# Layer 1 branch gates and merge moved to a token-major layout with 512-column weight blocks, with matching changes to PSUM banks, pools, step order and weight layout

A Trainium2 kernel in Tile, reviewed for correctness before it was run.

## The reference

~~~python
import math
import jax, jax.numpy as jnp
from jax import lax
import numpy as np
D_MODEL = 1024
BATCH = 1
SEQ = 256
DEPTH = 2
GRID_W = 64
CTX_LEN = 256
MIX = 256
N_BRANCH = 4
RET_HEADS = 4
RET_HEAD_DIM = MIX // RET_HEADS
CHUNK = 128
POOL_WINDOWS = (2, 4, 8, 16)
POOL_GROUP = MIX // len(POOL_WINDOWS)
FFT_GROUPS = 4
FFT_GROUP_DIM = MIX // FFT_GROUPS
D_FF = -(-8 * D_MODEL // (3 * 256)) * 256
IN_WIDTH = 9 * MIX + N_BRANCH * D_MODEL
ROPE_BASE = 10000.0
EPS = 1e-6
kernel_name = 'hybrid_retention_conv_fourier_pool_dit_block'
def rmsnorm(x, g):
    xf = x.astype(jnp.float32)
    y = xf * lax.rsqrt(jnp.mean(xf * xf, axis=-1, keepdims=True) + EPS)
    return (y * g.astype(jnp.float32)).astype(x.dtype)
def rope_1d(x, pos):
    half = x.shape[-1] // 2
    freqs = ROPE_BASE ** (-jnp.arange(half, dtype=jnp.float32) / half)
    ang = pos[:, None] * freqs[None, :]
    cos, sin = jnp.cos(ang), jnp.sin(ang)
    x1, x2 = x[..., :half], x[..., half:]
    return jnp.concatenate([x1 * cos - x2 * sin, x1 * sin + x2 * cos], axis=-1)
def rope_2d(x, rows, cols):
    half = x.shape[-1] // 2
    return jnp.concatenate([rope_1d(x[..., :half], rows), rope_1d(x[..., half:], cols)], axis=-1)
def heads(t):
    b, n, _ = t.shape
    return t.reshape(b, n, RET_HEADS, RET_HEAD_DIM).transpose(0, 2, 1, 3).astype(jnp.float32)
def retention_direction(q, k, v, log_g, s0, strict):
    b, h, n, dk = q.shape
    dv = v.shape[-1]
    nc = n // CHUNK
    idx = jnp.arange(CHUNK, dtype=jnp.float32)
    diff = idx[:, None] - idx[None, :]
    mask = (diff > 0) if strict else (diff >= 0)
    intra = jnp.where(mask[None], jnp.exp(log_g[:, None, None] * jnp.maximum(diff, 0.0)[None]), 0.0)
    q_decay = jnp.exp(log_g[:, None] * (idx + 1.0)[None])[None, :, :, None]
    k_decay = jnp.exp(log_g[:, None] * (CHUNK - 1.0 - idx)[None])[None, :, :, None]
    chunk_decay = jnp.exp(log_g * CHUNK)[None, :, None, None]
    def to_chunks(t):
        return jnp.moveaxis(t.reshape(b, h, nc, CHUNK, t.shape[-1]), 2, 0)
    def step(state, inp):
        qc, kc, vc = inp
        scores = jnp.einsum('bhid,bhjd->bhij', qc, kc) * intra[None]
        out = (jnp.einsum('bhij,bhjv->bhiv', scores, vc)
               + jnp.einsum('bhid,bhdv->bhiv', qc, state) * q_decay)
        state = state * chunk_decay + jnp.einsum('bhjd,bhjv->bhdv', kc * k_decay, vc)
        return state, out
    state, ys = lax.scan(step, s0, (to_chunks(q), to_chunks(k), to_chunks(v)))
    return jnp.moveaxis(ys, 0, 2).reshape(b, h, n, dv), state
def bidirectional_retention(q, k, v, log_g, s_fwd0, s_bwd0):
    y_f, s_f = retention_direction(q, k, v, log_g[0], s_fwd0, False)
    flip = lambda t: t[:, :, ::-1]
    y_b, s_b = retention_direction(flip(q), flip(k), flip(v), log_g[1], s_bwd0, True)
    return y_f + flip(y_b), s_f, s_b
def retention_output(y, g):
    mu = jnp.mean(y, axis=-1, keepdims=True)
    var = jnp.mean(jnp.square(y - mu), axis=-1, keepdims=True)
    y = (y - mu) * lax.rsqrt(var + EPS)
    b, h, n, d = y.shape
    y = y.transpose(0, 2, 1, 3).reshape(b, n, h * d)
    return (y * jax.nn.silu(g.astype(jnp.float32))).astype(g.dtype)
def short_conv(p, conv_w):
    bg, cg, xv = p[..., 4 * MIX:5 * MIX], p[..., 5 * MIX:6 * MIX], p[..., 6 * MIX:7 * MIX]
    u = jnp.pad(cg * xv, ((0, 0), (1, 1), (0, 0)))
    conv = u[:, :-2] * conv_w[0] + u[:, 1:-1] * conv_w[1] + u[:, 2:] * conv_w[2]
    return bg * conv
def fourier_mix(u):
    b, n, _ = u.shape
    z = jnp.fft.fft2(u.astype(jnp.float32).reshape(b, n, FFT_GROUPS, FFT_GROUP_DIM), axes=(1, 3), norm='ortho')
    return jnp.real(z).reshape(b, n, MIX).astype(u.dtype)
def multiscale_pool(u, pool_w, pool_scale):
    b, n, _ = u.shape
    uf = u.astype(jnp.float32)
    csum = jnp.concatenate([jnp.zeros((b, 1, MIX), jnp.float32), jnp.cumsum(uf, axis=1)], axis=1)
    t = jnp.arange(n)
    outs = []
    for gi, w in enumerate(POOL_WINDOWS):
        lo = jnp.clip(t - w // 2, 0, n)
        hi = jnp.clip(t - w // 2 + w, 0, n)
        sl = slice(gi * POOL_GROUP, (gi + 1) * POOL_GROUP)
        cs = csum[:, :, sl]
        mean = (cs[:, hi] - cs[:, lo]) / (hi - lo).astype(jnp.float32)[None, :, None]
        outs.append(mean - uf[:, :, sl])
    pooled = jnp.stack(outs, axis=2)
    mixed = jnp.einsum('bngi,gio->bngo', pooled, pool_w.astype(jnp.float32)).reshape(b, n, MIX)
    return (mixed * pool_scale.astype(jnp.float32)).astype(u.dtype)
def mixer_output(p, ret_y, conv_w, pool_w, pool_scale, w_branch, w_o):
    branches = (retention_output(ret_y, p[..., 3 * MIX:4 * MIX]),
                short_conv(p, conv_w),
                fourier_mix(p[..., 7 * MIX:8 * MIX]),
                multiscale_pool(p[..., 8 * MIX:9 * MIX], pool_w, pool_scale))
    gates = jax.nn.sigmoid(p[..., 9 * MIX:])
    merged = 0.0
    for i, br in enumerate(branches):
        merged = merged + gates[..., i * D_MODEL:(i + 1) * D_MODEL] * (br @ w_branch[i])
    return merged @ w_o
def swiglu(h, w_up, w_down):
    a, u = jnp.split(h @ w_up, 2, axis=-1)
    return (jax.nn.silu(a) * u) @ w_down
def setup_inputs(seed: int = 0) -> dict:
    key = jax.random.key(seed)
    ks = jax.random.split(key, 16)
    nrm = lambda k, shape, s: jax.random.normal(k, shape, jnp.float32) * s
    base_decay = jnp.asarray(np.log(2.0 ** (5 + np.arange(RET_HEADS)) - 1.0).astype(np.float32))
    return {
        'x': nrm(ks[0], (BATCH, SEQ, D_MODEL), 1.0),
        'c': nrm(ks[1], (BATCH, D_MODEL), 1.0),
        'ctx': nrm(ks[2], (BATCH, CTX_LEN, D_MODEL), 1.0),
        'c_ctx': nrm(ks[3], (D_MODEL,), 1.0),
        'w_mod': nrm(ks[4], (DEPTH, D_MODEL, 6 * D_MODEL), 0.5 * D_MODEL ** -0.5),
        'b_mod': nrm(ks[5], (DEPTH, 6 * D_MODEL), 0.02),
        'norm_g': 1.0 + nrm(ks[6], (DEPTH, 4, D_MODEL), 0.02),
        'w_in': nrm(ks[7], (DEPTH, D_MODEL, IN_WIDTH), D_MODEL ** -0.5),
        'ret_decay': base_decay[None, None, :] + nrm(ks[8], (DEPTH, 2, RET_HEADS), 0.1),
        'conv_w': nrm(ks[9], (DEPTH, 3, MIX), 3 ** -0.5),
        'pool_w': nrm(ks[10], (DEPTH, len(POOL_WINDOWS), POOL_GROUP, POOL_GROUP), POOL_GROUP ** -0.5),
        'pool_scale': 1.0 + nrm(ks[11], (DEPTH, MIX), 0.02),
        'w_branch': nrm(ks[12], (DEPTH, N_BRANCH, MIX, D_MODEL), MIX ** -0.5),
        'w_o': nrm(ks[13], (DEPTH, D_MODEL, D_MODEL), D_MODEL ** -0.5),
        'ffn_w_up': nrm(ks[14], (DEPTH, D_MODEL, 2 * D_FF), D_MODEL ** -0.5),
        'ffn_w_down': nrm(ks[15], (DEPTH, D_FF, D_MODEL), D_FF ** -0.5),
    }
def reference(x, c, ctx, c_ctx, w_mod, b_mod, norm_g, w_in, ret_decay, conv_w, pool_w,
              pool_scale, w_branch, w_o, ffn_w_up, ffn_w_down):
    n = x.shape[1]
    ROWS = n // GRID_W
    rows = jnp.repeat(jnp.arange(ROWS, dtype=jnp.float32), GRID_W)
    cols = jnp.tile(jnp.arange(GRID_W, dtype=jnp.float32), ROWS)
    silu_c = jax.nn.silu(c)
    silu_cc = jax.nn.silu(c_ctx)
    scale_q = RET_HEAD_DIM ** -0.5
    for l in range(DEPTH):
        need_ctx = l < DEPTH - 1
        mod_l = (silu_c @ w_mod[l] + b_mod[l])[:, None, :]
        mod_c = (silu_cc @ w_mod[l] + b_mod[l])[None, None, :]
        sh1, sc1, g1, sh2, sc2, g2 = jnp.split(mod_l, 6, axis=-1)
        csh1, csc1, cg1, csh2, csc2, cg2 = jnp.split(mod_c, 6, axis=-1)
        h_lat = rmsnorm(x, norm_g[l, 0]) * (1.0 + sc1) + sh1
        h_ctx = rmsnorm(ctx, norm_g[l, 0]) * (1.0 + csc1) + csh1
        p_lat = h_lat @ w_in[l]
        p_ctx = h_ctx @ w_in[l]
        log_g = jax.nn.log_sigmoid(ret_decay[l].astype(jnp.float32))
        q_l = rope_2d(heads(p_lat[..., 0:MIX]) * scale_q, rows, cols)
        k_l = rope_2d(heads(p_lat[..., MIX:2 * MIX]), rows, cols)
        v_l = heads(p_lat[..., 2 * MIX:3 * MIX])
        q_c = heads(p_ctx[..., 0:MIX]) * scale_q
        k_c = heads(p_ctx[..., MIX:2 * MIX])
        v_c = heads(p_ctx[..., 2 * MIX:3 * MIX])
        s0 = jnp.zeros((x.shape[0], RET_HEADS, RET_HEAD_DIM, RET_HEAD_DIM), jnp.float32)
        y_c, s_f, s_b = bidirectional_retention(q_c, k_c, v_c, log_g, s0, s0)
        y_l, _, _ = bidirectional_retention(q_l, k_l, v_l, log_g, s_f, s_b)
        mix_lat = mixer_output(p_lat, y_l, conv_w[l], pool_w[l], pool_scale[l], w_branch[l], w_o[l])
        x = x + g1 * rmsnorm(mix_lat, norm_g[l, 1])
        h = rmsnorm(x, norm_g[l, 2]) * (1.0 + sc2) + sh2
        x = x + g2 * rmsnorm(swiglu(h, ffn_w_up[l], ffn_w_down[l]), norm_g[l, 3])
        if need_ctx:
            mix_ctx = mixer_output(p_ctx, y_c, conv_w[l], pool_w[l], pool_scale[l], w_branch[l], w_o[l])
            ctx = ctx + cg1 * rmsnorm(mix_ctx, norm_g[l, 1])
            hc = rmsnorm(ctx, norm_g[l, 2]) * (1.0 + csc2) + csh2
            ctx = ctx + cg2 * rmsnorm(swiglu(hc, ffn_w_up[l], ffn_w_down[l]), norm_g[l, 3])
    return x
_drawn_inputs = setup_inputs
def setup_inputs(seed=0):
    import zlib
    import numpy as np
    out = dict(_drawn_inputs(seed))
    spreads = {}
    factors = {}
    for name, (base, spread) in spreads.items():
        noise = np.random.default_rng([zlib.crc32(name.encode()), seed]).standard_normal(out[name].shape)
        drawn = base * np.exp(spread * noise) if base else spread * noise
        out[name] = __import__('jax').numpy.asarray(drawn.astype(out[name].dtype))
    for name, factor in factors.items():
        out[name] = (out[name] * factor).astype(out[name].dtype)
    return out
~~~

## The kernel before

This version passed the check below.

Parts that the change does not touch are left out, as marked.

~~~python
from contextlib import ExitStack
from functools import partial
import concourse.bass as bass
import concourse.tile as tile
from concourse import mybir
from concourse._compat import with_exitstack
F32 = mybir.dt.float32
F32R = mybir.dt.float32r
BF16 = mybir.dt.bfloat16
AF = mybir.ActivationFunctionType
ALU = mybir.AluOpType
AX = mybir.AxisListType
PSUM = bass.MemoryType.PSUM
DRAM = bass.MemoryType.DRAM
P = 128
D = 1024
KC = D // P
SEQ = 256
MIX = 256
HEADS = 4
DH = 64
NBR = 4
DFF = 2816
NF = DFF // P
DEPTH = 2
EPS = 1e-6
LOG2E = 1.4426950408889634
VROW = 528
PIECE = 33
NK = SEQ // 2 + 1
Q, K, V, G, BG, CG, XV, FU, PU, GATE = 0, 2, 4, 6, 8, 10, 12, 14, 16, 18
KEEP = 4
KEEPS = (4, 4, 4, 4)
AH = (3, 2, 2)
WARM = (2, 0.5, 0, 1)
WARM1 = 40
SOON = 12
class Block:
    def __init__(self, src, name, n=1024, split=True, tag=None):
        self.src, self.name, self.n, self.split = src, name, n, split
        self.tag = tag or ("raw" if split else "mraw")
        self.raw = self.hi = self.lo = self.at = None
        self.done = False
class Step:
    def __init__(self, blocks, fn, free=None, tick=True, ahead=2, lag=False):
        self.blocks, self.fn, self.tick, self.ahead, self.lag = blocks, fn, tick, ahead, lag
        self.free = blocks if free is None else free
class Weights:
    RAW, RING = 2, 4
# ... lines 50 to 68 left out
    def _load(self, b):
# ... lines 70 to 74 left out
        b.raw = self.rawp.tile([P, n], F32, tag=b.tag, name=f"raw_{b.name}")[:, : b.n]
# ... lines 76 to 78 left out
    def _split(self, b):
        if b.nth >= self.RING and not self.cutting[b.nth - self.RING].done:
            return False
        b.hi = self.ring.tile([P, 1280], F32R, tag="hi", name=f"hi_{b.name}")[:, : b.n]
        b.lo = self.ring.tile([P, 1280], F32R, tag="lo", name=f"lo_{b.name}")[:, : b.n]
# ... lines 84 to 88 left out
    def flush(self, n=RING):
        while self.lows and n:
            b, n = self.lows.pop(0), n - 1
            self.nc.vector.tensor_tensor(b.lo, b.raw, b.hi.bitcast(F32), op=ALU.subtract)
    def pump(self, step, blocks, ahead, lag):
        if ahead < 0:
            return
# ... lines 96 to 138 left out
def kernel_body(ctx: ExitStack, tc: tile.TileContext, a: dict, out: bass.AP):
    ctx.enter_context(tc.manual_schedule())
    nc = tc.nc
    def pool(name, bufs=1, stack=ctx, **kw):
        return stack.enter_context(tc.tile_pool(name=name, bufs=bufs, reuse_waits="tile", **kw))
# ... lines 144 to 152 left out
    def bank(tag, name, shape=None, keep=False):
# ... lines 154 to 156 left out
        t = psum.tile([P, 512], F32, tag=f"bank{i}", name=name)
# ... lines 158 to 170 left out
    def load(pl, shape, src, name, eng=None, **kw):
        t = pl.tile(shape, F32, name=name, **kw)
        (eng or nc.sync).dma_start(t, src)
        return t
    def split(hi, lo, src):
        nc.scalar.activation(hi, src, AF.Copy)
        nc.vector.tensor_tensor(lo, src, hi.bitcast(F32), op=ALU.subtract)
    def mm3s(todo, last):
        for n, (i, j) in enumerate(((0, 0), (0, 1), (1, 0))):
            for m, (ps, st, mv) in enumerate(todo):
                nc.tensor.matmul(ps, lhsT=st[i], rhs=mv[j], start=False, stop=last and n == 2 and m == len(todo) - 1)
    def mm3(ps, st, mv, first, last):
        nc.tensor.matmul(ps, lhsT=st[0], rhs=mv[0], start=first, stop=False)
        nc.tensor.matmul(ps, lhsT=st[0], rhs=mv[1], start=False, stop=False)
        nc.tensor.matmul(ps, lhsT=st[1], rhs=mv[0], start=False, stop=last)
    sides = []
    def tick(n=2):
        for g in sides[:n]:
            sides.remove(g)
# ... lines 190 to 199 left out
    mhalf = cst.tile([P, 4], F32, name="mhalf")
    nc.vector.memset(mhalf, -0.5)
    two = dec.tile([P, 2 * PIECE], F32, name="two")
    nc.vector.memset(two, 2.0)
    cs = cst.tile([P, KC, 32], F32, name="cs")
    nc.vector.memset(cs, 0.0)
    csig = cst.tile([P, 2, KC], F32, name="csig")
# ... lines 207 to 210 left out
    chan = cst.tile([P, DEPTH, 2, 4], F32, name="chan")
    bsel = cst.tile([P, 2], F32, name="bsel")
    e12 = dec.tile([P, 2, 2 * PIECE], F32, name="e12")
    kexp = dec.tile([P, 2, 2], F32, name="kexp")
# ... lines 215 to 219 left out
    gscr = dram.tile([DEPTH, 2, 2, D], F32, name="gscr")
# ... lines 221 to 235 left out
    def mod_tiles(l, g):
        return [cst.tile([P, 2, KC], F32, name=f"{n}{l}{g}") for n in ("am", "sh")]
# ... lines 238 to 249 left out
    def cond_rows():
        src = {}
        def one():
            for s in range(2):
                src[s] = right["g"].tile([P, D], F32, tag="grow", name=f"crw{s}")
                row = a["c_row"][s : s + 1, :]
                nc.sync.dma_start(src[s], bass.AP(row.tensor, row.offset, [[0, P], [1, D]]))
        def two():
            for s in range(2):
                crow[s] = right["g"].tile([P, D], F32, tag="big", name=f"crow{s}")
# ... lines 260 to 264 left out
    def rowed(l, kind, i, out, ns):
        b = Block(a["w_modt"][l, kind, i], f"mod{l}{kind}{i}", split=False)
        def fn():
            for s in range(ns):
                junk = md.tile([P, D], BF16, tag="rows", name="mjunk")
# ... lines 270 to 288 left out
    def gate_steps_of(l, which, ns):
        acc = []
        def out():
            if not acc:
                acc.append(sm.tile([P, 2, KC], F32, tag="gacc", name=f"gacc{l}{which}", bufs=2))
# ... lines 294 to 302 left out
    def gate_row(pl, l, which, s):
        t = pl.tile([P, D], F32, tag="grow", name=f"grow{l}{which}{s}", bufs=2)
# ... lines 305 to 307 left out
    vscr = [dram.tile([DEPTH * HEADS, VROW], F32, name=f"vscr{i}") for i in range(2)]
    kdec = cst.tile([P, DEPTH, 2, 2, HEADS], F32, name="kdec")
    def decays():
        n = 18
        t = lambda name: dec.tile([P, n], F32, name=name)
# ... lines 313 to 332 left out
        y = dec.tile([P, 2 * PIECE], F32, name="dy")
        nc.vector.tensor_scalar(y, e12[:, 0, :], lg[:, 0:1], None, op0=ALU.mult)
        nc.vector.scalar_tensor_tensor(y, e12[:, 1, :], lg[:, 1:2], y, op0=ALU.mult, op1=ALU.add)
        ky = dec.tile([P, DEPTH, 2, 2, HEADS], F32, name="dky")
# ... lines 337 to 343 left out
        v = dec.tile([P, 2 * PIECE], F32, name="dv")
# ... lines 345 to 353 left out
    def square(src, acc):
        junk = sm.tile([P, 512], BF16, tag="junk", name="junk", bufs=1)
        nc.scalar.activation(junk, src, AF.Square, scale=1.0 / 32.0, accum_out=acc)
    def rstd2(ss):
        ms = sm.tile([P, 1], F32, tag="ms", name="ms")
        nc.vector.tensor_scalar(ms, ss[:, 0:1], ss[:, 1:2], EPS, op0=ALU.add, op1=ALU.add)
        r = sm.tile([P, 1], F32, tag="rs", name="rs")
        nc.gpsimd.tensor_tensor(r, ms, mhalf[:, 0:1], op=ALU.pow)
        return r
    def pair(name):
        return sm.tile([P, 2], F32, tag="ss", name=name, bufs=6)
# ... lines 365 to 375 left out
    def modulate(todo, s, am, sh, h, end):
        sl = slice(s * SEQ, (s + 1) * SEQ)
        fs = []
        for n, (k, src) in enumerate(todo):
            f = sm.tile([P, SEQ], F32, tag="hf", name="hf", bufs=4)
# ... lines 381 to 392 left out
    def new_h(T, name):
        return [
            [hp.tile([P, T], F32R, tag=f"h{x}{k}", name=f"{name}{x}{k}") for k in range(KC)]
# ... lines 396 to 401 left out
    class Chain:
# ... lines 403 to 410 left out
        def one(self, t):
            acc = self.acc[t]
            self.prod[t] = right["g"].tile([P, 1024], F32, tag="big", name=f"prod{t}")
# ... lines 414 to 430 left out
        def scale_of(self, t):
            if not self.last:
                self.rs[t] = rstd2(self.ss[t])
        def two(self, t):
# ... lines 435 to 444 left out
        def turn(self, k0):
            l, which, s = self.l, self.which, self.s
            am, sh = mods[l, 1] if which == 0 else mods[l + 1, 0]
            todo = []
            for k in (k0, k0 + 1):
                pt = bank(self.ptag, f"xt{l}{which}{s}{k}")[:, :SEQ]
                for i, t in enumerate(self.ts):
                    nc.tensor.transpose(
                        pt[:, i * P : (i + 1) * P], self.prod[t][:, k * P : (k + 1) * P], ident
                    )
                todo.append((k, pt))
            modulate(todo, s, am, sh, self.hnext(), k0 == KC - 2)
        def norms(self, ts):
            if len(ts) == 1:
                (t,) = ts
                return [partial(self.one, t), lambda: (self.two(t), self.three(t)), lambda: None]
            if self.busy:
                return [partial(f, t) for f in (self.one, self.two, self.three) for t in ts]
            t, u = ts
            todo = [(self.one, t), (self.one, u), (self.add, t), (self.scale_of, t), (self.add, u)]
            todo += [(self.three, t), (self.scale_of, u), (self.three, u)]
            return [partial(f, x) for f, x in todo]
        def turns(self):
            return [partial(self.turn, k0) for k0 in range(0, KC, 2)]
    def staged(fns, wait=0):
        for _ in range(wait):
            yield
        for f in fns:
            f()
            yield
    ACC = {0: "aa", 1: "aa", 2: "bb", 3: "bm"}
    def doer(steps):
        def do(*fns):
            steps.append(Step([], lambda: [f() for f in fns], tick=False))
        return do
    def tail(steps, bl, fn, nt, chains, eager, before=None, ahead=2, keep=KEEP):
        do = doer(steps)
        m = keep - 2
        n = len(bl) - keep
        lead = 2 if before else 0
        for k, b in enumerate(bl[:lead]):
            steps.append(Step([b], partial(fn, b, k, (0, 1)), free=[], tick=False))
            do(partial(before, k))
        for k, b in enumerate(bl[:lead]):
            steps.append(Step([], partial(fn, b, k, (2, 3)), free=[b], tick=False))
            do(partial(before, lead + k))
        for k, b in enumerate(bl[:n]):
            if k < lead:
                continue
            steps.append(Step([b], partial(fn, b, k, range(nt)), tick=False))
            if before and k + lead < n:
                do(partial(before, k + lead))
        if before:
            do(*[partial(before, k) for k in range(n, len(bl))])
        passes = [(0,), (1,)] + [(2, 3)] * (nt == 4)
        for ts in passes:
            final = ts == passes[-1]
            for j, b in enumerate(bl[n:]):
                hs = [(b, 0), (b, 1)] if len(ts) > 1 or j < m else [(bl[-2], j - m), (bl[-1], j - m)]
                for t in ts:
                    run = [partial(fn, x, bl.index(x), (t,), (half,)) for x, half in hs]
                    st = Step(([b] if len(ts) > 1 or j < m else bl[-2:]) if t == 0 else [], lambda run=run: [f() for f in run], tick=t > 0)
                    st.free = [b] if t == nt - 1 and (len(ts) > 1 or j < m) else bl[-2:] if t == nt - 1 and j == keep - 1 else []
                    st.ahead, st.lag = ahead if final else 2, final and nt == 2
                    if st.lag:
                        st.ahead = 1
                    steps.append(st)
            c = chains[ts[0] // 2]
            if final and nt == 2:
                do(drain_sides, partial(c.one, 1), partial(c.three, 0))
                steps[-1].lag, steps[-1].ahead = True, 1
                do(partial(c.two, 1), partial(c.three, 1))
                steps[-1].lag = True
            elif nt == 2:
                do(lambda c=c: sides.append(staged([partial(c.one, 0), partial(c.two, 0)])))
            elif final and eager:
                todo = c.norms(ts)
                do(*todo[:2])
                do(*todo[2:-1], flush, todo[-1])
                steps[-1].ahead, steps[-1].lag = ahead + 1, True
            else:
                todo = c.norms(ts) + (c.turns() if ts[-1] % 2 else [])
                do(lambda todo=todo: sides.append(staged(todo)))
    extra = []
    def mixer(l, h, hnext, start=None):
        T = 512 if l == 0 else 256
        NS = T // SEQ
        NT = T // P
        ptag = ["b"]
        outer, early, late = ExitStack(), ExitStack(), ExitStack()
        P_ = {}
        steps = []
        def rt(tag, shape, name, bufs=1):
            n = 1
            for x in shape:
                n *= x
            return cut(P_["t"].tile([P, n], F32, tag=tag, name=name, bufs=bufs), shape)
        def ot(shape, name):
            return cut(P_["o"].tile([P, T + 32], F32, tag="o", name=name), shape)
        br, fix = [], {}
        made = []
        vt = []
        do, at = doer(steps), partial
        def begin():
            bp = pool(f"br{l}", stack=outer)
            P_["m"] = pool(f"mg{l}", 2 if l == 0 else 4, stack=outer)
            P_["t"] = pool(f"rt{l}", stack=early)
            P_["o"] = pool(f"op{l}", 5 if l == 0 else 4, stack=early)
            for i in range(NBR):
                br.append([[bp.tile([P, T], F32R, name=f"br{l}{i}{c}{x}") for c in range(2)] for x in range(2)])
            t = P_["t"]
            vt.extend(rt(f"v{s}", [2, HEADS, DH], f"v{l}{s}") for s in range(2))
            fix["kt"] = rt("kt", [2, MIX], f"kt{l}")
            fix["pw"] = t.tile([P, 2, P], F32, name=f"pw{l}")
            nc.vector.memset(fix["pw"], 0.0)
        def fixed():
            t = P_["t"]
            fix["rope"] = load(t, [P, 2, SEQ], a["c_rope"], f"rope{l}")
            fix["fcs"] = load(t, [P, 2 * P], a["c_fd"], f"fcs{l}")
            fix["fcn"] = load(t, [P, 3, NK], a["c_fn"], f"fcn{l}")
            fix["inv"] = load(t, [P, 2, SEQ], a["c_inv"], f"inv{l}")
            for c in range(2):
                for j in range(2):
                    b = slice(j * DH, (j + 1) * DH)
                    nc.sync.dma_start(fix["pw"][b, c, b], a["pool_w"][l, 2 * c + j])
        def proj(blk, name, ps=None, cols=slice(0, T)):
            if ps is None:
                ps = bank(ptag[0], name)[:, :T]
            for k in range(KC):
                sl = slice(k * P, (k + 1) * P)
                mm3(
                    ps[:, cols],
                    (blk.hi[:, sl], blk.lo[:, sl]),
                    (h[0][k][:, cols], h[1][k][:, cols]),
                    k == 0,
# ... lines 580 to 582 left out
        def center(ps, t):
            v3 = ps.rearrange("p (h d) -> p h d", d=DH)
            vm = sm.tile([P, HEADS], F32, tag="vm", name=f"vm{l}{t}")
# ... lines 586 to 594 left out
        def v_step(blks, s, tag=None):
            ps = bank(tag or ptag[0], f"vps{l}{s}", [2, MIX])
            for t in (2 * s, 2 * s + 1):
                ts = slice(t * P, (t + 1) * P)
                for k in range(KC):
                    sl = slice((k % 4) * MIX, (k % 4 + 1) * MIX)
                    w = blks[k // 4]
                    mm3(
                        ps[:, t % 2, :],
                        (h[0][k][:, ts], h[1][k][:, ts]),
                        (w.hi[:, sl], w.lo[:, sl]),
                        k == 0,
                        k == KC - 1,
# ... lines 608 to 638 left out
        def both():
# ... lines 640 to 644 left out
            made.append("ret")
        def vrow(i, hh, at, dims):
            row = vscr[i][l * HEADS + hh : l * HEADS + hh + 1, 0:1]
            return bass.AP(row.tensor, row.offset + at, dims)
        def retention(c):
# ... lines 650 to 715 left out
            def variance(s, ys):
# ... lines 717 to 721 left out
                ms = sm.tile([P, 4], F32, tag="vms", name="vms")
# ... lines 723 to 747 left out
        def fourier(blk, c):
# ... lines 749 to 758 left out
            def rest():
# ... lines 760 to 770 left out
                for s in range(NS):
# ... lines 772 to 784 left out
                    si = sm.tile([P, SEQ], F32, tag="hf", name=f"fs{s}", bufs=4)
# ... lines 786 to 799 left out
        PW = SEQ + 16
        def pooling(blk, c):
# ... lines 802 to 825 left out
            def rest():
                yield
                pm = bank("a", f"pm{l}{c}")[:, :T]
                nc.tensor.matmul(
                    pm, lhsT=fix["pw"][:, c, :], rhs=z.rearrange("p s n -> p (s n)"), start=True, stop=True
                )
                f = ot([T], "pmf")
                nc.scalar.activation(f, pm, AF.Copy, scale=chan[:, l, c, 3:4])
                split(br[3][0][c], br[3][1][c], f)
            sides.append(rest())
        r3 = lambda x: x.rearrange("p (s n) -> p s n", n=SEQ)
# ... lines 837 to 854 left out
        def conv_bg(blk, c):
            ps = proj(blk, f"bg{l}{c}")
            w = cv["w"]
            nc.vector.tensor_tensor(w, w, ps, op=ALU.mult)
            split(br[1][0][c], br[1][1][c], w)
        def w_in(cb):
            return Block(a["w_in"][l, cb], f"in{l}{cb}")
        def add(fn, cb, *args):
            b = w_in(cb)
            steps.append(Step([b], lambda: fn(b, *args)))
        def add_many(fn, bl):
            steps.append(Step(bl, lambda: fn(bl)))
        def set_tag(t):
            ptag[0] = t
        def v_blocks():
            return [Block(a["w_v"][l, i], f"v{l}{i}") for i in range(2)]
        def qkg_steps(c):
            add(rotated, K + c, False, c)
            add(rotated, Q + c, True, c)
            add(g_step, G + c, c)
        def conv_steps(c):
            add(conv_cg, CG + c, c)
            add(conv_xv, XV + c, c)
            add(conv_bg, BG + c, c)
        mg, merged = {}, {}
        acc = {}
        def gate(blk, m, i):
            while i == 2 and not {0, 1} <= set(made) or i == 0 and "ret" not in made:
                tick()
            ps = proj(blk, f"gate{l}{m}{i}")
            sg = P_["m"].tile([P, T], F32, tag="sg", name="sg", bufs=2)
            nc.scalar.activation(sg, ps, AF.Sigmoid)
            pb = bank("b", f"pb{l}{m}{i}")[:, :T]
            for c in range(2):
                sl = slice(1024 + c * P, 1024 + (c + 1) * P)
                mm3(pb, (blk.hi[:, sl], blk.lo[:, sl]), (br[i][0][c], br[i][1][c]), c == 0, c == 1)
            if m not in mg:
                mg[m] = P_["m"].tile([P, T], F32, tag="mg", name="mg")
                nc.vector.tensor_tensor(mg[m], sg, pb, op=ALU.mult)
            else:
                nc.vector.tensor_tensor(sg, sg, pb, op=ALU.mult)
                nc.vector.tensor_tensor(mg[m], mg[m], sg, op=ALU.add)
        def close_early():
            drain_sides()
            early.close()
            P_["l"] = pool(f"lt{l}", stack=late)
            extra.append(P_["l"])
            extra[:-1] = []
            if l == 0:
                decp.close()
                xp = pool("xp", side="right")
                right["g"] = pool("gp", 2, side="right")
                for t in range(4):
                    src = a["x"] if t < 2 else a["ctx"]
                    xs[t] = load(xp, [P, D], src[(t % 2) * P : (t % 2 + 1) * P, :], f"xr{t}")
        def merge(m):
            parts = [P_["l"].tile([P, T], F32R, name=f"m{x}{l}{m}") for x in ("h", "l")]
            split(*parts, mg.pop(m))
            merged[m] = parts
        lead = 2 if l == 0 else 4
        GATES = [(m, i) for i in (1, 2, 3, 0) for m in range(lead)]
        GATES += [(m, i) for m in range(lead, KC) for i in (1, 2, 3, 0)]
        NFILL = 4
        seen = {}
        def gate_steps(todo):
            for m, i in todo:
                b = Block(a["w_gate"][l, m, i], f"gt{l}{m}{i}", 1280)
                steps.append(Step([b], lambda b=b, m=m, i=i: gate(b, m, i)))
                seen[m] = seen.get(m, 0) + 1
                if seen[m] == NBR:
                    if m == 0:
                        do(close_early)
                    do(at(merge, m))
        steps.append(Step([], begin, tick=False, ahead=-1 if l == 0 else 2))
        if l == 0:
            vps, kps, qps = {}, {}, {}
            def clear():
                z = rt("rr", [SEQ], "zero").bitcast(BF16)
                nc.vector.memset(z, 0.0)
                for i in range(2):
                    vps[i], kps[i] = bank("a", f"vps{i}", [2, MIX]), bank("a", f"kps{i}")
                ends = [x for i in range(2) for x in (vps[i].rearrange("p a b -> p (a b)"), kps[i])]
                z_ = lambda ps, first: nc.tensor.matmul(ps, lhsT=z[:, :P], rhs=z, start=first, stop=False)
                for n, rounds in enumerate(WARM):
                    for i in range(int(4 * rounds)):
                        z_(ends[i % 4], n == 0 and i < 4)
                    if n == 2:
                        for i in range(2):
                            qps[i] = bank("b", f"qps{i}", keep=True)
                            z_(qps[i], True)
                    yield
            def v_part(w, quarter, s):
                todo = []
                for t in (2 * s, 2 * s + 1):
                    ps, ts = vps[s][:, t % 2, :], slice(t * P, (t + 1) * P)
                    for k in (2 * quarter, 2 * quarter + 1):
                        sl = slice(k % 4 * MIX, (k % 4 + 1) * MIX)
                        todo.append((ps, (h[0][k][:, ts], h[1][k][:, ts]), (w.hi[:, sl], w.lo[:, sl])))
                for n, (i, j) in enumerate(((0, 0), (1, 0), (0, 1))):
                    for m, (ps, st, mv) in enumerate(todo):
                        nc.tensor.matmul(ps, lhsT=st[i], rhs=mv[j], start=False, stop=quarter == 3 and n == 2 and m == 3)
                if quarter == 3:
                    for j in range(2):
                        center(vps[s][:, j, :], 2 * s + j)
            def qk_part(w, quarter, isq, c, s):
                cols, ps = slice(s * SEQ, (s + 1) * SEQ), (qps if isq else kps)[c]
                todo = []
                for k in (2 * quarter, 2 * quarter + 1):
                    sl = slice(k % 4 * MIX + c * P, k % 4 * MIX + (c + 1) * P)
                    todo.append((ps[:, cols], (w.hi[:, sl], w.lo[:, sl]), (h[0][k][:, cols], h[1][k][:, cols])))
                mm3s(todo, quarter == 3 and s == 1)
                if quarter == 3 and s == 1:
                    rotate(ps, isq, c)
            steps += start(rt, ot, v_part, qk_part, fixed, clear())
            do(keep_not)
            for c in range(2):
                add(g_step, G + c, c)
            for c in range(2):
                add(fourier, FU + c, c)
                conv_steps(c)
            for c in range(2):
                add(pooling, PU + c, c)
        else:
            do(lambda: set_tag("a"))
            do(fixed)
            for c in range(2):
                add(fourier, FU + c, c)
            for c in range(2):
                conv_steps(c)
            gate_steps(GATES[:NFILL])
            do(drain_sides, lambda: set_tag("b"))
            add_many(lambda b: [v_step(b, s) for s in range(2)], v_blocks())
            qkg_steps(0)
            qkg_steps(1)
            for c in range(2):
                add(pooling, PU + c, c)
        def wo(blk, m, ts, hs=(0, 1)):
            for t in ts:
                if t not in acc:
                    acc[t] = [bank(ACC[t][n], f"wo{l}{t}{n}") for n in range(2)]
                st = [x[:, t * P : (t + 1) * P] for x in merged[m]]
                for n in hs:
                    mm3(acc[t][n], st, (blk.hi[:, halves[n]], blk.lo[:, halves[n]]), m == 0, m == KC - 1)
        chains = [Chain(l, 0, s, acc, "ab"[s], hnext) for s in range(NS)]
        gate_steps(GATES[NFILL if l else 0 :])
        do(*[c.load for c in chains])
        bl = [Block(a["w_o"][l, m], f"wo{l}{m}") for m in range(KC)]
        tail(steps, bl, wo, NT, chains, True, ahead=AH[l], keep=KEEPS[l])
        def close():
            late.close()
            outer.close()
        return steps, close, chains
    def ffn(l, h, hnext, before, chains):
        T = 512 if l == 0 else 256
        NS = T // SEQ
        outer, early, late = ExitStack(), ExitStack(), ExitStack()
        P_ = {}
        sh_, sl_, sc_ = [], [], []
        steps = []
        do, at = doer(steps), partial
        def begin():
            P_["s"] = pool(f"s{l}", stack=outer)
            P_["t"] = pool(f"ft{l}", 2, stack=early)
        pps = {}
        def up_mm(blk, b, cols, tag, ks=range(KC)):
            if b not in pps:
                pps[b] = bank(tag, f"up{l}{b}")[:, :T]
            for k in ks:
                sl = slice(k * P, (k + 1) * P)
                mm3(
                    pps[b][:, cols],
                    (blk.hi[:, sl], blk.lo[:, sl]),
                    (h[0][k][:, cols], h[1][k][:, cols]),
                    k == 0,
# ... lines 1029 to 1031 left out
        def up_a(f):
            sg = P_["t"].tile([P, T], F32, tag="sg", name="fsg")
            nc.scalar.activation(sg, pps[f], AF.Sigmoid)
            nc.vector.tensor_tensor(sg, sg, pps[f], op=ALU.mult)
            sgs[f] = sg
        def up_u(f):
            sg, u = sgs.pop(f), pps[NF + f]
            sf = P_["t"].tile([P, SEQ], F32, tag="sf", name="sf")
            nc.vector.tensor_tensor(sf, sg[:, :SEQ], u[:, :SEQ], op=ALU.mult)
            if NS == 2:
                sc = P_["s"].tile([P, SEQ], F32, name=f"sc{f}")
                nc.vector.tensor_tensor(sc, sg[:, SEQ:], u[:, SEQ:], op=ALU.mult)
                sc_.append(sc)
            hi = P_["s"].tile([P, SEQ], F32R, name=f"shi{f}")
            lo = P_["s"].tile([P, SEQ], F32R, name=f"slo{f}")
            split(hi, lo, sf)
            sh_.append(hi)
            sl_.append(lo)
        def up_block(b):
            return Block(a["w_up"][l, b], f"up{l}{b}")
        fs = list(range(NF))
        if NS == 2:
            lat, ctx_ = slice(0, SEQ), slice(SEQ, T)
            first = [(f, b, up_block(b)) for f in fs[:2] for b in (f, NF + f)]
            turn = chains[1].turn
            for n, (f, b, blk) in enumerate(first):
                ks = range(KC) if n < 3 else range(KC // 2)
                steps.append(Step([blk], lambda blk=blk, b=b, ks=ks: up_mm(blk, b, lat, "a", ks), free=[]))
            _, b3, blk3 = first[3]
            do(at(turn, 0), lambda: up_mm(blk3, b3, lat, "a", range(KC // 2, KC)), before, begin)
# ... lines 1062 to 1069 left out
            for n, (f, b, blk) in enumerate(first):
                def fn(f=f, b=b, blk=blk, n=n):
                    if n > 1:
                        up_mm(blk, b, ctx_, None)
# ... lines 1074 to 1088 left out
        for f in fs:
            for b in (f, NF + f):
                blk = up_block(b)
                def fn(f=f, b=b, blk=blk):
                    up_mm(blk, b, slice(0, T), "b")
                    (up_a if b == f else up_u)(f)
                steps.append(Step([blk], fn))
        acc, csplit = {}, {}
        def ctx_split(k):
            hi = P_["c"].tile([P, SEQ], F32R, tag="chi", name="chi")
            lo = P_["c"].tile([P, SEQ], F32R, tag="clo", name="clo")
            split(hi, lo, sc_[k])
            csplit[k] = (hi, lo)
        def down(blk, k, ts, hs=(0, 1)):
            for t in ts:
                if t not in acc:
# ... lines 1105 to 1141 left out
    def get_h(key, T):
        def fn():
            if key not in h:
                h[key] = new_h(T, f"h{key}")
# ... lines 1146 to 1148 left out
    def begin(rt, ot, v_part, qk_part, fixed, clear):
# ... lines 1150 to 1159 left out
        def x_sums(t):
            ss = pair("ss0")
            for n in range(2):
                if t % 2:
                    junk = md.tile([P, D], BF16, tag="rows", name="xjunk")[:, :512]
# ... lines 1165 to 1171 left out
        def x_scale(t):
            for n in range(2):
# ... lines 1174 to 1176 left out
                else:
                    nc.scalar.activation(x, x, AF.Copy, scale=sc)
        def x_norm(ts, between=lambda: None):
            for t in ts:
                x_sums(t)
# ... lines 1182 to 1205 left out
        def mod_part(quarter, pair, blk):
            ps = mod_mm(quarter, pair, blk.raw)
            if pair == 3:
                rows[quarter] = md.tile([P, 512], F32, tag="rows", name="modrows")[:, :P]
# ... lines 1210 to 1217 left out
        qb = [Block(a["w_q0"][i], f"q0{i}") for i in range(2)]
        def part(fn, quarter, bl, free, *args):
            b = bl[quarter // 2]
            add(partial(fn, b, quarter, *args), blocks=[b], free=[b] if free and quarter % 2 else [])
        V_ = lambda q, s: part(v_part, q, vb, s == 1, s)
        K_ = lambda q, c, s: part(qk_part, q, kb, c * s == 1, False, c, s)
        Q_ = lambda q, c, s: part(qk_part, q, qb, c * s == 1, True, c, s)
# ... lines 1225 to 1232 left out
        raw0 = [ring.tile([P, 1280], F32R, tag=("hi", "lo")[j % 2], name=f"mod0{j}")[:, :D].bitcast(F32) for j in range(4)]
# ... lines 1234 to 1267 left out
        for q in range(4):
# ... lines 1269 to 1294 left out
            if q == 3:
                steps[-1].ahead = 2
            if q == 1:
                split_of(qb[1])
            for c in range(2):
                Q_(q, c, 1)
                if q == 3:
                    steps[-1].ahead = 2
        add(lambda: list(decay))
        return steps
    mix0, end0, ch0 = mixer(0, h0, get_h("m0", 512), begin)
    start = next(i for i, st in enumerate(mix0) if st.tick)
    steps = mix0[:start] + weave(mix0[start:], cond_rows() + gate_steps_of(0, 0, 2) + mod_steps(0, 1, 2), 21, 46)
    class Later:
# ... lines 1309 to 1316 left out
    mix1, end2, ch1 = mixer(1, Later("f0"), get_h("m1", 256))
    mix1.insert(0, Step([], end1, tick=False))
    steps += mix1
    ff1, end3 = ffn(1, Later("m1"), None, end2, ch1)
    steps += ff1
    weights = Weights(nc, rawp, ring, steps, start)
    for n, st in enumerate(steps):
        weights.pump(n, st.blocks, st.ahead, st.lag)
        st.fn()
        for b in st.free:
            b.done = True
        if st.tick:
            tick()
    drain_sides()
    end3()
def _layouts(v):
    import numpy as np
    c = np.ascontiguousarray
    d = {"x": c(v["x"][0]), "ctx": c(v["ctx"][0])}
    d["c_in"] = c(np.stack([v["c"][0].reshape(KC, P).T, v["c_ctx"].reshape(KC, P).T], 1))
    wm = v["w_mod"][0][:, : 2 * D].reshape(4, 2, P, 2, 4, 2, P)
    d["w_mod"] = c(wm.transpose(4, 0, 2, 1, 3, 5, 6)).reshape(4, 4, P, 1024)
    d["w_modt"] = c(v["w_mod"].transpose(0, 2, 1)).reshape(DEPTH, 6, KC, P, D)
    d["c_row"] = c(np.stack([v["c"][0], v["c_ctx"]]))
    d["b_col"] = c(v["b_mod"].reshape(DEPTH, 6, KC, P).transpose(3, 0, 1, 2))
    d["g_col"] = c(v["norm_g"].reshape(DEPTH, 4, KC, P).transpose(3, 0, 1, 2))
    wi = v["w_in"].reshape(DEPTH, KC, P, 50, P).transpose(0, 3, 2, 1, 4)
    d["w_in"] = c(wi).reshape(DEPTH, 50, P, 1024)
    wv = v["w_in"][:, :, 512:768].reshape(DEPTH, 2, 4, P, MIX).transpose(0, 1, 3, 2, 4)
    d["w_v"] = c(wv).reshape(DEPTH, 2, P, 1024)
    wk = v["w_in"][0][:, 256:512].reshape(2, 4, P, MIX).transpose(0, 2, 1, 3)
    d["w_k0"] = c(wk).reshape(2, P, 1024)
    wq = v["w_in"][0][:, :256].reshape(2, 4, P, MIX).transpose(0, 2, 1, 3)
    d["w_q0"] = c(wq).reshape(2, P, 1024)
    wg = d["w_in"][:, GATE:].reshape(DEPTH, NBR, KC, P, 1024).transpose(0, 2, 1, 3, 4)
    wb = v["w_branch"].reshape(DEPTH, NBR, 2, P, KC, P).transpose(0, 4, 1, 3, 2, 5)
    d["w_gate"] = np.concatenate([wg, wb.reshape(DEPTH, KC, NBR, P, 2 * P)], 4)
    d["w_in"] = c(d["w_in"][:, :GATE])
    d["w_o"] = c(v["w_o"]).reshape(DEPTH, KC, P, D)
    wu = v["ffn_w_up"].reshape(DEPTH, KC, P, 2 * NF, P).transpose(0, 3, 2, 1, 4)
    d["w_up"] = c(wu).reshape(DEPTH, 2 * NF, P, 1024)
    d["w_down"] = c(v["ffn_w_down"]).reshape(DEPTH, NF, P, D)
    chan = np.concatenate([v["conv_w"], v["pool_scale"][:, None]], 1)
    d["chan"] = c(chan.reshape(DEPTH, 4, 2, P).transpose(3, 0, 2, 1))
    d["pool_w"] = c(v["pool_w"])
    r = v["ret_decay"]
    byrow = np.repeat(r.transpose(0, 2, 1).reshape(DEPTH * HEADS, 2), 16, axis=0)
    d["ret"] = c(np.concatenate([byrow, np.repeat(r.reshape(1, 16), P, axis=0)], 1))
    return d
def _constants():
    import numpy as np
    f4 = np.float32
# ... lines 1369 to 1371 left out
    e = (p[:, None] % 16) * PIECE + np.arange(PIECE) - 256
    e = np.concatenate([e, -e], 1)
    d["c_e12"] = np.stack([np.maximum(e, 0), np.maximum(-e, 0)], 1).astype(f4)
    j = p[:, None] + P * np.arange(2)
    d["c_kexp"] = np.stack([255 - j, j], 2).astype(f4)
    freqs = (f4(10000.0) ** (-np.arange(16, dtype=f4) / f4(16))).astype(f4)
    n = np.arange(SEQ)
    pos = np.stack([n // 64, n % 64]).astype(f4)
    ang = pos[(p // 32) % 2] * freqs[p % 16][:, None]
    cos, sin = np.cos(ang).astype(f4), np.sin(ang).astype(f4)
    sin = np.where((p % 32 < 16)[:, None], -sin, sin)
    d["c_rope"] = np.stack([cos, sin], 1).astype(f4)
    k = np.arange(DH)
    ph = 2 * np.pi * ((k[:, None] * k) % DH) / DH
    fd = np.zeros((P, 2, P))
    for g in range(2):
        s = slice(g * DH, (g + 1) * DH)
        fd[s, 0, s], fd[s, 1, s] = np.cos(ph), np.sin(ph)
    d["c_fd"] = fd.reshape(P, 2 * P).astype(f4)
    ph = 2 * np.pi * ((n[:, None] * n) % SEQ) / SEQ
    ph = ph[:P, :NK]
    fn = np.stack([np.cos(ph), -np.sin(ph), np.broadcast_to((-1.0) ** np.arange(NK), (P, NK))], 1) / 128.0
    d["c_fn"] = np.ascontiguousarray(fn).astype(f4)
    inv = np.zeros((P, 2, SEQ))
    for g, w in enumerate((2, 4, 8, 16)):
# ... lines 1397 to 1400 left out
def kernel(**inputs):
# ... lines 1402 to 1407 left out
    for name, x in feed.items():
        arrays[f"in_{name}"] = x
        args[name] = nc.dram_tensor(f"in_{name}", x.shape, mybir.dt.from_np(x.dtype), kind="ExternalInput").ap()
    out = nc.dram_tensor("out_0", (SEQ, D), F32, kind="ExternalOutput").ap()
# ... lines 1412 to 1416 left out
~~~

## The change

In layer 1 there are only 256 latent tokens, so the old gate matmuls streamed just 256 columns per weight load. The change makes the activations stationary and the gate and branch weights moving. Each matmul then covers 512 output channels for one 128-token tile, with the K loop split over four weight blocks plus one branch block. The gated sums are built token-major, then transposed back on the tensor engine and split into high and low parts for `w_o`. A fourth bank joins the "b" group so that two gate accumulators and two branch products fit, and layer 0 keeps its old path.

~~~diff
--- before.py
+++ after.py
@@ -476,9 +476,9 @@
     def doer(steps):
         def do(*fns):
             steps.append(Step([], lambda: [f() for f in fns], tick=False))
         return do
-    def tail(steps, bl, fn, nt, chains, eager, before=None, ahead=2, keep=KEEP):
+    def tail(steps, bl, fn, nt, chains, eager, before=None, ahead=2, keep=KEEP, mids={}):
         do = doer(steps)
         m = keep - 2
         n = len(bl) - keep
         lead = 2 if before else 0
@@ -493,8 +493,10 @@
                 continue
             steps.append(Step([b], partial(fn, b, k, range(nt)), tick=False))
             if before and k + lead < n:
                 do(partial(before, k + lead))
+            if k in mids:
+                do(mids[k])
         if before:
             do(*[partial(before, k) for k in range(n, len(bl))])
         passes = [(0,), (1,)] + [(2, 3)] * (nt == 4)
         for ts in passes:
@@ -546,9 +548,11 @@
         vt = []
         do, at = doer(steps), partial
         def begin():
             bp = pool(f"br{l}", stack=outer)
-            P_["m"] = pool(f"mg{l}", 2 if l == 0 else 4, stack=outer)
+            P_["m"] = pool(f"mg{l}", 2, stack=outer)
+            if l:
+                banks["b"] += [banks["m"].pop()]
             P_["t"] = pool(f"rt{l}", stack=early)
             P_["o"] = pool(f"op{l}", 5 if l == 0 else 4, stack=early)
             for i in range(NBR):
                 br.append([[bp.tile([P, T], F32R, name=f"br{l}{i}{c}{x}") for c in range(2)] for x in range(2)])
@@ -878,10 +882,8 @@
             add(conv_bg, BG + c, c)
         mg, merged = {}, {}
         acc = {}
         def gate(blk, m, i):
-            while i == 2 and not {0, 1} <= set(made) or i == 0 and "ret" not in made:
-                tick()
             ps = proj(blk, f"gate{l}{m}{i}")
             sg = P_["m"].tile([P, T], F32, tag="sg", name="sg", bufs=2)
             nc.scalar.activation(sg, ps, AF.Sigmoid)
             pb = bank("b", f"pb{l}{m}{i}")[:, :T]
@@ -910,16 +912,67 @@
         def merge(m):
             parts = [P_["l"].tile([P, T], F32R, name=f"m{x}{l}{m}") for x in ("h", "l")]
             split(*parts, mg.pop(m))
             merged[m] = parts
-        lead = 2 if l == 0 else 4
+        wide, gts, mgs = 512, {}, {}
+        def gate_wide(blk, g, i, kp):
+            for t in range(NT):
+                if kp == 0:
+                    gts[t] = bank("b", f"gate{l}{g}{i}{t}")
+                ts = slice(t * P, (t + 1) * P)
+                for j in range(2):
+                    k, sl = 2 * kp + j, slice(j * wide, (j + 1) * wide)
+                    mm3(gts[t], [x[k][:, ts] for x in h], (blk.hi[:, sl], blk.lo[:, sl]), k == 0, k == KC - 1)
+                if kp == 3:
+                    sg = gts[t, "s"] = P_["m"].tile([P, wide], F32, tag="sg", name="sg")
+                    nc.scalar.activation(sg, gts[t], AF.Sigmoid)
+        def branch_wide(blk, g, i):
+            while i == 2 and not {0, 1} <= set(made) or i == 0 and "ret" not in made:
+                tick()
+            for t in range(NT):
+                pb = bank("b", f"pb{l}{g}{i}{t}")
+                ts = slice(t * P, (t + 1) * P)
+                for c in range(2):
+                    sl = slice(c * wide, (c + 1) * wide)
+                    mm3(pb, [x[c][:, ts] for x in br[i]], (blk.hi[:, sl], blk.lo[:, sl]), c == 0, c == 1)
+                sg = gts.pop((t, "s"))
+                if (g, t) not in mgs:
+                    mgs[g, t] = P_["m"].tile([P, wide], F32, tag="mg", name="mg")
+                    nc.vector.tensor_tensor(mgs[g, t], sg, pb, op=ALU.mult)
+                else:
+                    nc.vector.tensor_tensor(sg, sg, pb, op=ALU.mult)
+                    nc.vector.tensor_tensor(mgs[g, t], mgs[g, t], sg, op=ALU.add)
+        def merge_wide(g, half):
+            pt = bank("b", f"mt{l}{g}{half}", [2, T])
+            for j in range(2):
+                for t in range(NT):
+                    src = mgs[g, t][:, (2 * half + j) * P : (2 * half + j + 1) * P]
+                    nc.tensor.transpose(pt[:, j, t * P : (t + 1) * P], src, ident)
+            for j in range(2):
+                m = 4 * g + 2 * half + j
+                merged[m] = [P_["l"].tile([P, T], F32R, name=f"m{x}{l}{m}") for x in ("h", "l")]
+                split(*merged[m], pt[:, j, :])
+        ORDER = [(g, i) for g in range(2) for i in (1, 2, 3, 0)]
+        def wide_steps(todo):
+            for g, i in todo:
+                for kp in range(5):
+                    b = Block(a["w_gate1"][g, i, kp], f"gt{l}{g}{i}{kp}")
+                    if kp < 4:
+                        steps.append(Step([b], lambda b=b, g=g, i=i, kp=kp: gate_wide(b, g, i, kp)))
+                    else:
+                        steps.append(Step([b], lambda b=b, g=g, i=i: branch_wide(b, g, i)))
+                    if (g, i) == (1, 1) and kp in (1, 2):
+                        do(at(merge_wide, 0, kp - 1))
+                if (g, i) == (0, 0):
+                    do(close_early)
+        lead = 2
         GATES = [(m, i) for i in (1, 2, 3, 0) for m in range(lead)]
         GATES += [(m, i) for m in range(lead, KC) for i in (1, 2, 3, 0)]
-        NFILL = 4
+        NFILL = 1
         seen = {}
         def gate_steps(todo):
             for m, i in todo:
-                b = Block(a["w_gate"][l, m, i], f"gt{l}{m}{i}", 1280)
+                b = Block(a["w_gate"][m, i], f"gt{l}{m}{i}", 1280)
                 steps.append(Step([b], lambda b=b, m=m, i=i: gate(b, m, i)))
                 seen[m] = seen.get(m, 0) + 1
                 if seen[m] == NBR:
                     if m == 0:
@@ -980,9 +1033,9 @@
             for c in range(2):
                 add(fourier, FU + c, c)
             for c in range(2):
                 conv_steps(c)
-            gate_steps(GATES[:NFILL])
+            wide_steps(ORDER[:NFILL])
             do(drain_sides, lambda: set_tag("b"))
             add_many(lambda b: [v_step(b, s) for s in range(2)], v_blocks())
             qkg_steps(0)
             qkg_steps(1)
@@ -995,12 +1048,16 @@
                 st = [x[:, t * P : (t + 1) * P] for x in merged[m]]
                 for n in hs:
                     mm3(acc[t][n], st, (blk.hi[:, halves[n]], blk.lo[:, halves[n]]), m == 0, m == KC - 1)
         chains = [Chain(l, 0, s, acc, "ab"[s], hnext) for s in range(NS)]
-        gate_steps(GATES[NFILL if l else 0 :])
+        if l:
+            wide_steps(ORDER[NFILL:])
+        else:
+            gate_steps(GATES)
         do(*[c.load for c in chains])
         bl = [Block(a["w_o"][l, m], f"wo{l}{m}") for m in range(KC)]
-        tail(steps, bl, wo, NT, chains, True, ahead=AH[l], keep=KEEPS[l])
+        mids = {1: at(merge_wide, 1, 0), 2: at(merge_wide, 1, 1)} if l else {}
+        tail(steps, bl, wo, NT, chains, True, ahead=AH[l], keep=KEEPS[l], mids=mids)
         def close():
             late.close()
             outer.close()
         return steps, close, chains
@@ -1349,9 +1406,12 @@
     wq = v["w_in"][0][:, :256].reshape(2, 4, P, MIX).transpose(0, 2, 1, 3)
     d["w_q0"] = c(wq).reshape(2, P, 1024)
     wg = d["w_in"][:, GATE:].reshape(DEPTH, NBR, KC, P, 1024).transpose(0, 2, 1, 3, 4)
     wb = v["w_branch"].reshape(DEPTH, NBR, 2, P, KC, P).transpose(0, 4, 1, 3, 2, 5)
-    d["w_gate"] = np.concatenate([wg, wb.reshape(DEPTH, KC, NBR, P, 2 * P)], 4)
+    d["w_gate"] = np.concatenate([wg, wb.reshape(DEPTH, KC, NBR, P, 2 * P)], 4)[0]
+    w1 = np.stack([v["w_in"][1][:, GATE * P :].reshape(D, NBR, 2, 512)[:, i] for i in range(NBR)])
+    w1 = np.concatenate([w1, v["w_branch"][1].reshape(NBR, 2 * P, 2, 512)], 1).reshape(NBR, 5, 2, P, 2, 512)
+    d["w_gate1"] = c(w1.transpose(4, 0, 1, 3, 2, 5)).reshape(2, NBR, 5, P, 1024)
     d["w_in"] = c(d["w_in"][:, :GATE])
     d["w_o"] = c(v["w_o"]).reshape(DEPTH, KC, P, D)
     wu = v["ffn_w_up"].reshape(DEPTH, KC, P, 2 * NF, P).transpose(0, 3, 2, 1, 4)
     d["w_up"] = c(wu).reshape(DEPTH, 2 * NF, P, 1024)
~~~

## The check

The check is the build for the chip, then a run in the instruction-level simulator with its race detector on. The run must end, and the outputs must be finite and agree with the reference within bounds. The ways it can end:

A. it passes
B. a data race: two accesses to the same memory (SBUF, PSUM or DRAM) that nothing orders, a PSUM bank conflict among them
C. a semaphore race: a wait that different increments can meet, or an increment or clear that is not ordered with a wait and can change what the wait sees
D. deadlock or hang: instructions wait on each other for ever, whether the build finds the cycle, the simulator stops, or the run times out
E. NaN or inf turns up in an output or on the way
F. wrong values: finite, but they differ from the reference by more than the check allows
G. a read of memory that was never written or still holds another tile's data, or an access out of bounds
H. the build refuses the kernel: no space, an operand or instruction that the hardware rules do not allow, or a check of the builder such as low-precision accumulation
I. the chip stops the program with an error

## The review, before the run

**Weight layout: safe.** `w1` is (4, 1280, 2, 512), reshaped to (4, 5, 2, 128, 2, 512). The transpose `(4, 0, 1, 3, 2, 5)` gives `[g, i, kp, p, j, col]`. `gate_wide` reads k = 2·kp + j at columns `j*wide`, and block kp = 4 holds the two branch row tiles. `w_gate[...][0]` matches `a["w_gate"][m, i]`.

**Matmul shapes: safe.** lhsT is `x[k][:, ts]`, 128 tokens. The moving operand and the output are 512 fp32 wide, exactly one bank. `start` falls at k = 0 and `stop` at k = 7. `for x in h` on `Later` should work through indexing, since `new_h` gives two lists.

**SBUF slots: safe.**
- `sg` has two slots, both filled at kp = 3 and consumed at kp = 4.
- `mg` has two slots. `mgs[0, t]` is last read by `merge_wide(0, ·)` after kp 1 and 2 of (1, 1), and `mgs[1, t]` is first written at kp = 4 of that group.
- The `mg1` pool grows from 1536 to 2048 floats per partition, the size layer 0 already uses.

**Merge order: safe.** `close_early` opens `P_["l"]` after (0, 0), before any merge. The `mids` calls fill merged 4..7 after `w_o` blocks 1 and 2. Blocks 0..3 need only merged 0..3. The `w_o` accumulators use four "a" banks and the transposes use "b". `split` from PSUM has one PSUM input per Vector instruction.

**Guard removed from `gate`: doubtful.** Layer 0 no longer ticks until `made` holds both Fourier halves and "ret". In layer 1, sides are drained before i = 2, so the Fourier half of that guard could matter only in layer 0. If side work is still pending there, `br[2]` or `br[0]` is read before its write. Between `fourier(1)` and the first i = 2 gate lie eight ticks of two advances each, which may suffice.

**PSUM bank lifetime in the fill: least trust.** Formerly a gate's `ps` and `pb` were allocated and consumed within one step. Now `gts[t] = bank("b", ...)` is allocated at kp = 0 and held over three ticks until the sigmoid at kp = 3. Anything that ticks and takes "b" banks rotates through the same four.

The layer 0 FFN leaves such work. Its last pass appears to take the non-eager branch, which appends `c.norms(ts) + c.turns()` for the context chain to `sides`. The later `do(drain_sides, lambda: set_tag("b"))` before `v_blocks` fits this. So does `busy`, because only the mixer 0 and FFN 0 context chains call `norms` with two tiles.

The busy form gives six norm functions plus four turns, ten in all. Only eight ticking steps precede the fill (two Fourier, six conv), so at least two turns remain.

Each `turn` allocates two banks from `self.ptag`. Mixer chains use `"ab"[s]`, so s = 1 is "b". The FFN constructor is hidden, but starting layer 1 on "a" and switching to "b" only after the drain suggests "b" again.

Assuming round-robin rotation:
- kp 0: `gts` takes b0 and b1.
- The tick after kp 0: a turn takes b2 and b3.
- The tick after kp 1 (kp 2 if Fourier sides share the ticks): the next turn takes b0 and b1, still held by `gts`.

That turn's transposes must wait for the `gts` tiles to be released, which needs the kp = 3 matmuls and the sigmoid. Those matmuls stand behind the transposes in the tensor engine's program order under `manual_schedule`. This is a slot cycle, found at build. The kernel has `keep=True` for banks held this way (`qps`), and `gts` does not use it. The old fill projections took "a" through `ptag`.

After the drain, retention sides seem to use "a", as pooling does, so later groups look safe: gates take two banks, branches two, and merges come between.

**Numerics.** The same three-product split is used and fp32 transposes already appear in `turn`, so no concern.

The forecast rests on the hidden FFN chain tag. If it is "a", the version probably passes.

A 0.33, B 0.03, C 0.01, D 0.46, E 0.01, F 0.03, G 0.08, H 0.04, I 0.01

Forecast: D

## The result

The version deadlocked.

~~~text
DeadlockException: Deadlock detected!
Tile xt0114_7106 (needed by I-7107, InstMatmult from kernel.py::452) is waiting for a slot of tag 'bank6' of pool 'psum' (bufs=1); all of that tag's slots are held by gate1010_7060.
Tile raw_in10_7124 (needed by I-7125, InstDMACopy from kernel.py::77) is waiting for a slot of tag 'raw' of pool 'rawp' (bufs=2); all of that tag's slots are held by raw_gt1014_6970, raw_v11_7058.
If the tiles on a line above must be live at the same time, raise bufs= for their tag or give some of them another tag.
  line 1472, in kernel: with tile.TileContext(nc) as tc:
~~~

## The repair

A later version passed the same check. Against the failing version:

~~~diff
--- before.py
+++ after.py
@@ -911,26 +911,28 @@
                     xs[t] = load(xp, [P, D], src[(t % 2) * P : (t % 2 + 1) * P, :], f"xr{t}")
         def merge(m):
             parts = [P_["l"].tile([P, T], F32R, name=f"m{x}{l}{m}") for x in ("h", "l")]
             split(*parts, mg.pop(m))
             merged[m] = parts
         wide, gts, mgs = 512, {}, {}
         def gate_wide(blk, g, i, kp):
             for t in range(NT):
                 if kp == 0:
-                    gts[t] = bank("b", f"gate{l}{g}{i}{t}")
+                    gts[t, "i"] = banks["b"][0]
+                    gts[t] = bank("b", f"gate{l}{g}{i}{t}", keep=True)
                 ts = slice(t * P, (t + 1) * P)
                 for j in range(2):
                     k, sl = 2 * kp + j, slice(j * wide, (j + 1) * wide)
                     mm3(gts[t], [x[k][:, ts] for x in h], (blk.hi[:, sl], blk.lo[:, sl]), k == 0, k == KC - 1)
                 if kp == 3:
                     sg = gts[t, "s"] = P_["m"].tile([P, wide], F32, tag="sg", name="sg")
                     nc.scalar.activation(sg, gts[t], AF.Sigmoid)
+                    banks["b"].append(gts[t, "i"])
         def branch_wide(blk, g, i):
             while i == 2 and not {0, 1} <= set(made) or i == 0 and "ret" not in made:
                 tick()
             for t in range(NT):
                 pb = bank("b", f"pb{l}{g}{i}{t}")
                 ts = slice(t * P, (t + 1) * P)
                 for c in range(2):
                     sl = slice(c * wide, (c + 1) * wide)
                     mm3(pb, [x[c][:, ts] for x in br[i]], (blk.hi[:, sl], blk.lo[:, sl]), c == 0, c == 1)
~~~

## Which parts matter

Each of these was run through the same check:

- only the part of the repair at lines 920 to 920 (from `gts[t] = bank("b", f"gate{l}{g}{i}{t}")`) of the failing version: was refused by the build ("IndexError: pop from empty list /   line 1383, in kernel_body: st.fn() /   line 963, in <lambda>: steps.append(Step([b], lambda b=b, g=g, i=i: branch_wide(b, g, i)))")

## Why

**The fault.** `gate_wide` allocates its accumulator at one step and releases it three steps later, from a bank tag that other work rotates through. At kp 0 it runs `gts[t] = bank("b", f"gate{l}{g}{i}{t}")`. The last reader is the sigmoid under `if kp == 3:`. Every block of `wide_steps` is a `Step` with the default `tick=True`, so the main loop calls `tick()` after kp 0, 1 and 2. Those ticks advance whatever is in `sides`.

In the old `gate`, `proj`, the sigmoid and the branch product all ran inside one step, so no tick fell between them.

**Who meets whom.**
- `gate1010` is l=1, g=0, i=1, t=0: the first token tile of the fill group run by `wide_steps(ORDER[:NFILL])`.
- `xt0114` is l=0, which=1, s=1, k=4: the first bank of `turn(4)` of layer 0's FFN context chain, still queued as side work. The message shows that it draws from the same banks.

**Rotation.** The repair reads the next bank as `banks["b"][0]` and returns one with `append`, which points to a first-in, first-out list (the body of `bank` is partly left out). After `banks["b"] += [banks["m"].pop()]`, and with four banks as the review counted, an index returns on the fourth later allocation. `gate1010` took bank6 and `gate1011` the next one. Two allocations followed, which fits `turn(2)`, and then `xt0114` drew bank6 again.

**The cycle, in code order.** The holder comes first: `gate1010` with its kp 0 matmuls. The waiter follows: the transpose of `xt0114`. After that come the remaining matmuls into `gate1010` and its sigmoid.

Tensor work is taken to stay in written order under `tc.manual_schedule()`, which fits the message. The transpose waits for bank6. Bank6 waits for the kp 3 matmuls and the sigmoid. Those matmuls stand behind the transpose.

**Which tick.** If one counter numbers tiles and instructions, as `xt0114_7106` and `I-7107` suggest, 45 numbers lie between 7060 and 7106. Three kp steps would need:
- 36 matmuls and the `gate1011` tile;
- a turn with 2 banks, 4 transposes and 2 `hf` tiles;
- at least 4 writes of `h` for that turn.

That is 49, too many. So the tick after kp 1 fits.

**The second line of the message.** `raw_in10` is numbered after `xt0114` and waits for weight buffers. It looks like a consequence: later splits are stuck behind the same stall. The pump code is partly left out, so this is not proved.

**The repair.** `keep=True` takes the two gate banks out of the rotation. Side work that draws from this tag then reuses only the other two, which are consumed ahead of any later user. `gts[t, "i"] = banks["b"][0]` remembers the index, and `banks["b"].append(gts[t, "i"])` returns it once the sigmoid is written. Later users of that bank then come after the gate's last reader in code order. This cures the cycle and does not merely silence the check.

**What the part run decides.** With `keep=True` but without the `append`, tracing ends in `IndexError: pop from empty list` inside `branch_wide`. Each group removes two of four banks and returns none. The second group empties the list, and its `pb` allocation finds nothing. So the return is needed as well. That run stopped while tracing, so it does not itself show the deadlock gone. The index and append lines without `keep=True` were not run.

**Not involved.** The weight layout, the `mg` pool size, the `mids` hooks and the guard removed from `gate` all stand unchanged in the version that passed.

## On a chip

The build refuses the kernel, so nothing reaches the chip, but the conflict is real. The Trainium skill's page on TensorE says matmuls start and complete in program order, so a transpose that waited for the bank would block for ever the matmuls that free it. Without the wait, it would write over a half-built gate sum in that bank (code; not run).

## The review in hindsight

The review forecast D and named the mechanism. The deciding step was "Formerly a gate's `ps` and `pb` were allocated and consumed within one step. Now `gts[t] = bank("b", ...)` is allocated at kp = 0 and held over three ticks". From there it asked what the ticks could run. It counted ten functions of the context chain against eight ticks, and saw that a turn would come back to a held bank.

The message matches closely: an FFN 0, s=1 turn waits for the bank of the first gate tile. The review also pointed to `keep=True`, which the repair uses.

Its main assumptions about lines not printed were the FFN chain's bank tag, the round-robin rotation and the non-eager last pass of that FFN. It marked all three, and they fit the result. Its doubt about the guard removed from `gate` came to nothing: the passing version leaves the guard out too.

## What to carry to other kernels

When a change splits one step into several and holds a PSUM bank across them, list everything that may run between those steps and draw from the same bank rotation, leftovers of the previous phase included. Count allocations until the held index comes round again. If that happens before the holder's last read, and the new user precedes the holder's remaining matmuls on the same engine, whose work is kept in written order, the build deadlocks. Taking a bank out of the rotation in a step that repeats must be paired with returning it after its last reader, or the list can run empty, as it did in the partial repair.
